# A change to a kernel

A Trainium2 kernel in Tile. Each change is traced through the code before it is run; then its result is given, and at the end why.

## The inputs

From the reference program:

~~~python
D_MODEL = 1024
BATCH = 1
SEQ = 512
DEPTH = 2
GRID_W = 64
CTX_LEN = 256
N_MIXERS = 2
N_ATTN_LAYERS = (DEPTH + 1) // 2
N_SSM_LAYERS = DEPTH // 2
EPS = 1e-6
HEAD_DIM = 64
N_HEADS = D_MODEL // HEAD_DIM
N_KV_HEADS = N_HEADS // 4
Q_PER_KV = N_HEADS // N_KV_HEADS
Q_DIM = N_HEADS * HEAD_DIM
QKV_DIM = (N_HEADS + 2 * N_KV_HEADS) * HEAD_DIM
WINDOW = 128
BLOCK = 128
ROPE_FREQS = HEAD_DIM // 4
ROPE_BASE = 10000.0
D_INNER = 2 * D_MODEL
SSM_HEAD_DIM = 64
SSM_HEADS = D_INNER // SSM_HEAD_DIM
SSM_GROUPS = 8
HEADS_PER_GROUP = SSM_HEADS // SSM_GROUPS
D_STATE = 128
D_CONV = 3
CHUNK = 128
CONV_DIM = D_INNER + 2 * SSM_GROUPS * D_STATE
IN_PROJ_DIM = D_INNER + CONV_DIM + 2 * SSM_HEADS
D_FF = ((8 * D_MODEL // 3 + 255) // 256) * 256
kernel_name = "hybrid_swa_ssd_diffusion_trunk"
F32 = jnp.float32
_drawn_inputs = setup_inputs
def setup_inputs(seed: int = 0) -> dict:
    key = jax.random.key(seed)
    ks = jax.random.split(key, 24)
    nrm = lambda k, shape, s: jax.random.normal(k, shape, F32) * s
    dt_init = jnp.exp(jax.random.uniform(ks[16], (N_SSM_LAYERS, 2, SSM_HEADS), F32,
                                         minval=math.log(1e-3), maxval=math.log(1e-1)))
    return {
        "x": nrm(ks[0], (BATCH, SEQ, D_MODEL), 1.0),
        "c": nrm(ks[1], (BATCH, D_MODEL), 1.0),
        "ctx": nrm(ks[2], (BATCH, CTX_LEN, D_MODEL), 1.0),
        "c_ctx": nrm(ks[3], (D_MODEL,), 1.0),
        "ada_w": nrm(ks[4], (DEPTH, D_MODEL, 6 * D_MODEL), 0.5 * D_MODEL ** -0.5),
        "ada_b": nrm(ks[5], (DEPTH, 6 * D_MODEL), 0.01),
        "norm_mix_g": 1.0 + nrm(ks[6], (DEPTH, D_MODEL), 0.05),
        "norm_ffn_g": 1.0 + nrm(ks[7], (DEPTH, D_MODEL), 0.05),
        "attn_w_qkv": nrm(ks[8], (N_ATTN_LAYERS, D_MODEL, QKV_DIM), D_MODEL ** -0.5),
        "attn_w_o": nrm(ks[9], (N_ATTN_LAYERS, Q_DIM, D_MODEL), Q_DIM ** -0.5),
        "attn_sinks": nrm(ks[10], (N_ATTN_LAYERS, N_HEADS), 1.0),
        "ssm_w_in": nrm(ks[11], (N_SSM_LAYERS, D_MODEL, IN_PROJ_DIM), D_MODEL ** -0.5),
        "ssm_conv_w": nrm(ks[12], (N_SSM_LAYERS, D_CONV, CONV_DIM), D_CONV ** -0.5),
        "ssm_conv_b": nrm(ks[13], (N_SSM_LAYERS, CONV_DIM), 0.01),
        "ssm_dt_bias": dt_init + jnp.log(-jnp.expm1(-dt_init)),
        "ssm_A_log": jnp.log(jax.random.uniform(ks[14], (N_SSM_LAYERS, 2, SSM_HEADS), F32, minval=1.0, maxval=16.0)),
        "ssm_D": 1.0 + nrm(ks[15], (N_SSM_LAYERS, SSM_HEADS), 0.1),
        "ssm_norm_g": 1.0 + nrm(ks[17], (N_SSM_LAYERS, D_INNER), 0.05),
        "ssm_w_out": nrm(ks[18], (N_SSM_LAYERS, D_INNER, D_MODEL), D_INNER ** -0.5),
        "ffn_w_gate": nrm(ks[19], (DEPTH, D_MODEL, D_FF), D_MODEL ** -0.5),
        "ffn_w_up": nrm(ks[20], (DEPTH, D_MODEL, D_FF), D_MODEL ** -0.5),
        "ffn_w_down": nrm(ks[21], (DEPTH, D_FF, D_MODEL), D_FF ** -0.5),
        "final_norm_g": 1.0 + nrm(ks[22], (D_MODEL,), 0.05),
    }
def setup_inputs(seed=0):
    import zlib
    import numpy as np
    out = dict(_drawn_inputs(seed))
    spreads = {}
    factors = {'ada_b': 3.406,
     'norm_mix_g': 2.797,
     'attn_sinks': 64.0,
     'ssm_conv_b': 8.0,
     'ssm_D': 44.944,
     'ssm_norm_g': 3.928}
    for name, (base, spread) in spreads.items():
        noise = np.random.default_rng([zlib.crc32(name.encode()), seed]).standard_normal(out[name].shape)
        drawn = base * np.exp(spread * noise) if base else spread * noise
        out[name] = __import__('jax').numpy.asarray(drawn.astype(out[name].dtype))
    for name, factor in factors.items():
        out[name] = (out[name] * factor).astype(out[name].dtype)
    return out
~~~

## The kernel

This version passes the check below. Parts that the changes do not touch are left out, as marked.

~~~python
from contextlib import ExitStack
import numpy as np
import concourse.bass as bass
import concourse.tile as tile
from concourse import mybir
from concourse._compat import with_exitstack
F32 = mybir.dt.float32
F32R = mybir.dt.float32r
AF = mybir.ActivationFunctionType
ALU = mybir.AluOpType
AX = mybir.AxisListType
PSUM = bass.MemoryType.PSUM
P = 128
D = 1024
KT = D // P
L = 512
NL = L // P
C = 256
NC_ = C // P
NT = NL + NC_
# ... lines 21 to 26 left out
def shape_consts():
    p = np.arange(P)[:, None]
    f = np.arange(P)[None, :]
    ident = (p == f).astype(np.float32)
# ... lines 31 to 47 left out
        self.nc, self.raw, self.pools = nc, raw, []
# ... lines 49 to 54 left out
        t = self.raw.tile([P, 1024], F32, tag="raw", name=f"raw{self.n}")
# ... lines 56 to 105 left out
def kernel_body(ctx: ExitStack, tc: tile.TileContext, x, c, ctx_in, c_ctx, ada_w, ada_b,
# ... lines 107 to 111 left out
    cp = ctx.enter_context(tc.tile_pool(name="cp", bufs=1))
    raw = ctx.enter_context(tc.tile_pool(name="raw", bufs=4))
    w1 = ctx.enter_context(tc.tile_pool(name="w1", bufs=4, reuse_waits="tile"))
    small = ctx.enter_context(tc.tile_pool(name="small", bufs=4))
    dram = ctx.enter_context(tc.tile_pool(name="dram", bufs=1, space=bass.MemoryType.DRAM))
# ... lines 117 to 119 left out
    w2 = es_w.enter_context(tc.tile_pool(name="w2", bufs=4, reuse_waits="tile"))
# ... lines 121 to 126 left out
    ident = cp.tile([P, P], F32, name="ident")
# ... lines 128 to 134 left out
    a_neg = cp.tile([P, 64], F32, name="a_neg")
# ... lines 136 to 140 left out
    pt = es_k.enter_context(tc.tile_pool(name="ptK", bufs=1, space=PSUM, reuse_waits="tile"))
    pk = es_k.enter_context(tc.tile_pool(name="pkA", bufs=6, space=PSUM, reuse_waits="tile"))
    with tc.tile_pool(name="init", bufs=1) as ip:
# ... lines 144 to 161 left out
        tp = pk.tile([P, 512], F32, tag="kv", name="tpA")
# ... lines 163 to 178 left out
    def ada_steps(layer, ja, jb, ch, pp, slots=None):
        nm = f"{layer}_{ja}_{ch}"
        slots = slots or [(raw, "raw")]
# ... lines 182 to 200 left out
        tp = ps
# ... lines 202 to 205 left out
        for i, j in enumerate((ja, jb)):
# ... lines 207 to 214 left out
            if j in (2, 5) and ch == 3:
# ... lines 216 to 218 left out
                rows = sb[0:16, i * P:(i + 1) * P]
# ... lines 220 to 271 left out
    hp = es_o.enter_context(tc.tile_pool(name="hA", bufs=NT, reuse_waits="tile"))
# ... lines 273 to 280 left out
        def tile(self, shape, dt, tag=None, name=None, bufs=None):
            return self.pool.tile(shape, dt, tag=self.tag, name=name, **self.kw)
# ... lines 283 to 307 left out
        for ta, tb_ in pairs:
# ... lines 309 to 353 left out
    def rope(ps, t, nh, name):
# ... lines 355 to 361 left out
        for s in range(2):
            nc.vector.tensor_tensor(out=v4(t2[:, :n])[:, :, :, s, :], in0=v4(ps[:, :n])[:, :, :, 1 - s, :],
                                    in1=sv[:, :, s, :].unsqueeze(1).broadcast_to([P, nh, 2, 16]), op=ALU.mult)
        nc.gpsimd.tensor_tensor(out=t1[:, :n], in0=t1[:, :n], in1=t2[:, :n], op=ALU.add)
# ... lines 366 to 368 left out
    kth = atp.tile([P, 4, L + C], F32R, name="kth")
    ktl = atp.tile([P, 4, L + C], F32R, name="ktl")
    vt = [None] * NT
    kk_of = {}
    def kv_evac(t):
        ps = kvp[t]
        vt[t] = atp.tile([P, 4, 64], F32, name=f"v_{t}")
        nc.scalar.copy(out=vt[t], in_=ps[:, 256:512].rearrange("p (g d) -> p g d", g=4))
        kf = rope(ps, t, 4, f"k{t}") if t < NL else ps[:, 0:256]
        kf = kf.rearrange("p (g d) -> p g d", g=4).unsqueeze(2).broadcast_to([P, 4, 2, 64])
        kk = kk_of[t] = late.tile([P, 2, 4, 2, 64], F32R, tag="pr", name=f"kk_{t}", bufs=6)
        nc.scalar.copy(out=kk[:, 0], in_=kf)
        nc.vector.tensor_tensor(out=kk[:, 1], in0=kf, in1=kk[:, 0].bitcast(F32), op=ALU.subtract)
    def k_turn(t, pools):
        k0 = (t - NL) * P if t >= NL else C + t * P
        for i, dst in enumerate((kth, ktl)):
            tp = pools[i].tile([P, 512], F32R, tag="t", name=f"ktp_{t}_{i}")
            for g in range(4):
                nc.tensor.transpose(tp[:, g * P:(g + 1) * P], kk_of[t][:, i, g], identr)
            nc.scalar.copy(out=dst[:, :, k0:k0 + P], in_=tp.rearrange("p (g k) -> p g k", g=4).bitcast(F32))
    qT, qhl, qps = {}, {}, {}
    def q_gemm(w, k, pool):
        t, b = work[w]
        if k == 0:
            qps[w] = pool.tile([P, 512], F32, tag="g", name=f"q_{t}_{b}")
# ... lines 394 to 396 left out
    def q_evac(w):
# ... lines 398 to 402 left out
        nc.scalar.copy(out=q[:, :, 0, :], in_=qf)
        nc.vector.tensor_tensor(out=q[:, :, 1, :], in0=qf, in1=q[:, :, 0, :].bitcast(F32), op=ALU.subtract)
    def q_turn(w, i):
# ... lines 406 to 408 left out
        tp = pt.tile([P, 512], F32R, tag="t", name=f"qtp_{t}_{b}_{i}")
        for r in range(4):
            nc.tensor.transpose(tp[:, r * P:(r + 1) * P], qhl[w][:, 4 * i + r], identr)
        nc.scalar.copy(out=qT[t, b][:, 4 * i:4 * i + 4, :], in_=tp.rearrange("p (g k) -> p g k", g=4).bitcast(F32))
# ... lines 413 to 431 left out
    pt = es_a.enter_context(tc.tile_pool(name="ptA", bufs=3, space=PSUM, reuse_waits="tile"))
# ... lines 433 to 435 left out
    oh, ol = [None] * NT, [None] * NT
# ... lines 437 to 439 left out
    def scores(t, b, h0, nh):
# ... lines 441 to 449 left out
        if t >= NL:
            S = psS.tile([P, 1024], F32, tag="S", name=f"S_{nm}")
            for r in range(nh):
                for i, kk in enumerate((kth, ktl)):
                    nc.tensor.matmul(S[:, r * C:(r + 1) * C], lhsT=q[:, h0 + r, :], rhs=kk[:, g, 0:C], start=i == 0, stop=i == 1)
            sv = S.rearrange("p (r n) -> p r n", r=nh)
            nc.vector.tensor_reduce(out=mx, in_=sv, axis=AX.X, op=ALU.max)
            nc.scalar.copy(out=pr[:, :, :n], in_=sv)
            yield
        for r in range(nh if t < NL else 0):
            S = psS.tile([P, 1024], F32, tag="S", name=f"S_{nm}_{r}")
            pv = pr[:, r, :n]
            for i, kk in enumerate((kth, ktl)):
                nc.tensor.matmul(S[:, 256:512], lhsT=q[:, h0 + r, :], rhs=kk[:, g, 0:C], start=i == 0, stop=i == 1)
                nc.tensor.matmul(S[:, 512:512 + n - C], lhsT=q[:, h0 + r, :],
                                 rhs=kk[:, g, C + k_lo * P:C + (k_hi + 1) * P], start=i == 0, stop=i == 1)
# ... lines 466 to 470 left out
            nc.vector.tensor_tensor_reduce(out=pv, in0=sv, in1=mk, scale=1.0, scalar=-3e38,
                                           op0=ALU.add, op1=ALU.max, accum_out=mx[:, r:r + 1])
            if r == 0:
                yield
# ... lines 475 to 477 left out
        yield
    def weights(t, b, h0, nh):
# ... lines 480 to 484 left out
        for r in range(nh):
            pv = pr[:, r, :n + 1]
            nc.scalar.activation(out=pv, in_=pv, func=AF.Exp, bias=neg[:, r:r + 1], scale=0.125, accum_out=den[:, r:r + 1])
        nc.vector.reciprocal(out=rin, in_=den)
# ... lines 489 to 492 left out
    def evac(dst, src):
        nc.scalar.copy(out=dst, in_=src)
    def values(t, b, h0, nh):
# ... lines 496 to 501 left out
        def turn(k0):
            kts = keys[k0:k0 + 4 // nh]
            m = w * len(kts)
            tp = pt.tile([P, 512], F32, tag="t", name=f"ptp_{nm}_{k0}")
            for a in range(len(kts)):
                for r in range(nh):
                    nc.tensor.transpose(tp[:, a * w + r * P:a * w + (r + 1) * P], pr[:, r, (k0 + a) * P:(k0 + a + 1) * P], ident)
            ph = late.tile([P, 512], F32, tag="ph", name=f"ph_{nm}_{k0}", bufs=3)
            evac(ph[:, :m], tp[:, :m])
            turned.append(ph)
        def use(k0):
# ... lines 513 to 519 left out
            for a, kt in enumerate(keys[k0:k0 + 4 // nh]):
# ... lines 521 to 524 left out
            if k0 + 4 // nh >= len(keys) and (h0 + nh) % 4 == 0:
                pov = po.pop((t, g))[:, 0:2 * P].rearrange("p (a q) -> p a q", a=2)
                nc.scalar.copy(out=oh[t][:, 2 * g:2 * g + 2, :], in_=pov)
# ... lines 528 to 532 left out
    for w, (t, b) in enumerate(work):
# ... lines 534 to 553 left out
    def filler(i, share):
        need = max([(p_ + 1) / (f_[0] - i) if f_[0] > i else 99 for p_, f_ in enumerate(fill)] or [0])
        owed[0] += need * share
        while owed[0] >= 0.5:
            k_ = next((k for k, f_ in enumerate(fill) if f_[1] <= i), None)
# ... lines 559 to 584 left out
    for i, u in enumerate(seq):
# ... lines 586 to 616 left out
    pools["nrm"] = es_n.enter_context(tc.tile_pool(name="nrm0", bufs=2, side="right", reuse_waits="tile"))
    es_b = ExitStack()
    tb = es_b.enter_context(tc.tile_pool(name="tB", bufs=2, reuse_waits="tile"))
    pm = ctx.enter_context(tc.tile_pool(name="pm", bufs=2, space=PSUM, reuse_waits="tile"))
    psum = {k: PP(pm, k) for k in "abcd"}
    x_mid = dram.tile([NT, P, D], F32, name="x_mid")
    def h_tiles(name, ctx_too=True):
        hr, hc = pools["hr"], pools["hc"]
        r = [hr.tile([P, KT, L], F32R, tag="lat_hi", name=f"{name}_lh"), hr.tile([P, KT, L], F32R, tag="lat_lo", name=f"{name}_ll")]
        if ctx_too:
            r += [hc.tile([P, KT, C], F32R, tag="ctx_hi", name=f"{name}_ch"), hc.tile([P, KT, C], F32R, tag="ctx_lo", name=f"{name}_cl")]
# ... lines 628 to 640 left out
    def add_gated(xt, ps, gate, hf, tmp, name):
# ... lines 642 to 644 left out
        nc.gpsimd.tensor_tensor(out=xt[:, sl], in0=xt[:, sl], in1=g, op=ALU.add)
    class Blocks:
# ... lines 647 to 655 left out
        def put(self, j, ks, src):
            hi, lo = [x_[:, ks] for x_ in self.f[j]]
            nc.scalar.copy(out=hi, in_=src)
            nc.vector.tensor_tensor(out=lo, in0=src, in1=hi.bitcast(F32), op=ALU.subtract)
        def factors(self, more, tmp):
# ... lines 661 to 663 left out
            for i in range(2):
                ks = slice(2 * i, 2 * i + 2)
                b11, b12, b21, b22 = tmp[i], *tmp[2:]
                for e, (t_, b) in enumerate(((b11, q[0, 0]), (b12, q[0, 1]), (b22, q[1, 1]), (b21, q[1, 0]))):
                    eng = nc.gpsimd if e < 2 else nc.vector
                    eng.tensor_tensor(out=t_, in0=b[0][:, ks].bitcast(F32), in1=b[1][:, ks].bitcast(F32), op=ALU.add)
# ... lines 670 to 684 left out
    for t, hf in [(t, hf) for t in (4, 0, 1, 5) for hf in range(2)] + [(t, hf) for hf in range(2) for t in (2, 3)]:
# ... lines 686 to 689 left out
        ps = psum["ab"[hf]].tile([P, 512], F32, name=f"wo_{t}_{hf}")
# ... lines 691 to 704 left out
    w2 = es_w.enter_context(tc.tile_pool(name="w2f", bufs=2, reuse_waits="tile"))
    W.pools = [w1, w1, w2]
    W.at = 2
    slots = [(raw, "raw"), (raw, "raw"), (w1, "whi"), (w2, "wlo")]
    def ffn(layer, h, extra, acc, xt, gate, es, sections, order, between, up_done, finish, mid):
# ... lines 710 to 712 left out
        bufs = 2 + max(sections)
# ... lines 714 to 718 left out
        def parts(a, m):
            r = pair(F32R, m)
            for (ah, al), (_, u_) in zip(r, a):
                nc.scalar.copy(out=ah, in_=u_)
                (nc.vector if (layer, m) in ((0, 18), (1, 20)) else nc.gpsimd).tensor_tensor(out=al, in0=u_, in1=ah.bitcast(F32), op=ALU.subtract)
            return r
        def up_first():
            a = pair(F32, "f0")
            us = [[[x_.rearrange("p (k n) -> p k n", k=KT) for x_ in W.split(src(w, m))] for w in (ffn_gate, ffn_up)] for m in range(2)]
            for e in range(8):
                y_, x_, i = e // 4, e // 2 % 2, e % 2
                ps = psum["ad"[e % 2]].tile([P, 512], F32, name=f"p_{layer}_{y_}_{x_}_{i}")[:, 0:nh]
                wh, wl = us[x_][i]
# ... lines 732 to 738 left out
                g_, u_ = [t_[:, q[y_]] for t_ in a[x_]]
# ... lines 740 to 746 left out
        def up_strassen(m):
# ... lines 748 to 750 left out
            for e, (i, j) in enumerate(seq):
                (c11, c12), (c21, c22) = [[a[x_][i][:, s_] for s_ in q] for x_ in range(2)]
                ps = psum["ac"[e % 2]].tile([P, 512], F32, name=f"p_{layer}_{m}_{i}_{j}")[:, 0:nh]
# ... lines 754 to 758 left out
                if j == 1:
                    nc.scalar.copy(out=c12, in_=ps)
                for to, other in {1: (), 2: ((c11, c12),), 6: ((c12, c12),), 7: ((c21, c12),), 5: ((c12, c12), (c22, c21)), 3: ((c12, c12),),
                                  4: ((c21, c21),)}[j]:
                    nc.vector.tensor_tensor(out=to, in0=ps, in1=other, op=ALU.add)
            for x_, (g_, u_) in enumerate(a):
                nc.scalar.activation(out=g_, in_=g_, func=AF.Silu)
                (nc.vector if x_ else nc.gpsimd).tensor_tensor(out=u_, in0=u_, in1=g_, op=ALU.mult)
            return parts(a, m)
        m0 = 0
        for si, size in enumerate(sections):
# ... lines 770 to 777 left out
            wd = [W.split(ffn_down[layer][m * P:(m + 1) * P, :].unsqueeze(1)) for m in ms]
# ... lines 779 to 782 left out
            def down(t, hf, i0, i1):
                if i0 == 0:
                    pd[t, hf] = psum["bd"[hf]].tile([P, 512], F32, name=f"pd_{layer}_{si}_{t}_{hf}")
# ... lines 786 to 792 left out
            for t, hf in groups:
# ... lines 794 to 798 left out
                elif si == 0:
                    nc.scalar.copy(out=acc[t][:, sl], in_=ps)
                else:
                    nc.vector.tensor_tensor(out=acc[t][:, sl], in0=ps, in1=acc[t][:, sl], op=ALU.add)
# ... lines 803 to 806 left out
    for t in range(NT):
# ... lines 808 to 811 left out
    def ada_between(m):
        if m == 4:
            G2.extend(load_gate(0, 5, 2))
        if m == 18:
            for e, t in enumerate((4, 5, 0, 1, 2, 3)):
                r = raw.tile([P, D], F32, tag="raw", name=f"xr_{t}")
                nc.sync.dma_start(out=r, in_=x_mid[t])
                nc.gpsimd.tensor_tensor(out=xt[t], in0=xt[t], in1=G2[0 if t < NL else 1], op=ALU.mult)
                nc.vector.tensor_tensor(out=xt[t], in0=xt[t], in1=r, op=ALU.add)
        if m in [1,3,5,7,9,11,13,15,17,19] and chunks:
            ada_chunk(*chunks.pop(0), psum["d"], slots)
# ... lines 823 to 834 left out
    def up_done():
        es_t.close()
        es_q.close()
        pools["hr"] = ctx.enter_context(tc.tile_pool(name="hR", bufs=1, side="right", reuse_waits="tile"))
        pools["gt"] = ctx.enter_context(tc.tile_pool(name="gt", bufs=2, side="right", reuse_waits="tile"))
        pools["hc"] = es_h.enter_context(tc.tile_pool(name="hC", bufs=1, side="right", reuse_waits="tile"))
        pools["nrm"] = es_n1.enter_context(tc.tile_pool(name="nrm", bufs=2, side="right", reuse_waits="tile"))
        es_m[0] = on_pe()
    es_h, es_n1 = ExitStack(), ExitStack()
    hD = []
    def first_norm(t, hf, ps, tf):
# ... lines 846 to 848 left out
        if not hD:
            hD.extend(h_tiles("hD"))
        turn_oldest(keep=1)
        for k_ in LA[t]:
            if k_ == "n":
                steps.append(ada_steps(*chunks.pop(0), psum["d"], slots))
# ... lines 855 to 857 left out
        norm_later(xt[t], 0 if t < NL else 1, 1, 0, h_slice(hD, t), f"l1_{t}")
# ... lines 859 to 870 left out
    ENGINES = [mybir.EngineType.PE, mybir.EngineType.DVE, mybir.EngineType.Activation, mybir.EngineType.Pool, mybir.EngineType.SP]
    sc = es_s.enter_context(tc.tile_pool(name="sc", bufs=1, reuse_waits="tile"))
    y_mid = dram.tile([NL, P, DIN], F32, name="y_mid")
    scst = sc.tile([P, 5 * P], F32, name="scst")
    nc.scalar.dma_start(out=scst, in_=ssm_c)
    tri = [scst[:, i * P:(i + 1) * P] for i in range(5)]
    dskip = sc.tile([P, 32], F32, name="dskip")
    nc.scalar.dma_start(out=dskip, in_=ssm_D[0].partition_broadcast(P))
    dtb = sc.tile([64, 1], F32, name="dtb")
    nc.scalar.dma_start(out=dtb, in_=dt_bias[0].rearrange("d h -> (d h)").unsqueeze(1))
    dt = sc.tile([P, NT, 64], F32, name="dt")
    cum = sc.tile([P, NL, 64], F32, name="cum")
    ecum = sc.tile([P, NL, 64], F32, name="ecum")
    dtw = sc.tile([P, NT, 64], F32, name="dtw")
    dec = sc.tile([P, NL, 64], F32, name="dec")
    cum_rows = dram.tile([2, 32, L], F32, name="cum_rows")
    sp = es_s.enter_context(tc.tile_pool(name="sp", bufs=2, reuse_waits="tile"))
    def dt_steps():
        r_ = W.load(w_in[0][:, 6144:6208].rearrange("(k p) n -> p k n", p=P))[:, 0:512]
        yield
        wh, wl = [sp.tile([P, 512], F32R, tag="w", name=f"dt_w{i}") for i in range(2)]
        nc.scalar.copy(out=wh, in_=r_)
        nc.vector.tensor_tensor(out=wl, in0=r_, in1=wh.bitcast(F32), op=ALU.subtract)
        ta = sp.tile([P, 2048], F32, tag="H", name="dt_a", bufs=1)
        tb_ = sp.tile([P, 1024], F32, tag="y", name="dt_b", bufs=1)
        m = NT * 64
# ... lines 897 to 932 stand in the diff
        for d in range(2):
# ... lines 934 to 952 stand in the diff
            cs_ = slice(32 * d, 32 * d + 32)
            nc.tensor.matmul(pev[:, 0:NL, cs_], lhsT=tri[2 + d], rhs=da[:, 0:NL, cs_], start=True, stop=True)
            for u in range(2):
                t = NL + u
                far = u == d
# ... lines 958 to 964 stand in the diff
            self.ap, self.k = ap, k
        def load(self):
            self.raw = W.load(self.ap)
        def hi(self):
            W.at += W.at % 2
            self.h, self.l = W.slot(), W.slot()
            nc.scalar.copy(out=self.h, in_=self.raw)
        def lo(self):
            nc.vector.tensor_tensor(out=self.l, in0=self.raw, in1=self.h.bitcast(F32), op=ALU.subtract)
            self.h, self.l = [x_.rearrange("p (k n) -> p k n", k=self.k) for x_ in (self.h, self.l)]
    banks = {"ac": "ab", "bd": "d"}
    turn_of = {"ac": 0, "bd": 0}
    def bank(kind, name):
        turn_of[kind] += 1
        tags = banks[kind]
        return psum[tags[turn_of[kind] % len(tags)]].tile([P, 512], F32, name=name)
    def group(g):
        r, st, steps = {}, {}, {}
        def new(name, shape, **kw):
            r[name] = sp.tile(shape, F32, tag=name, name=f"{name}_{g}", **kw)
        def step(name):
            def add(f):
                steps[name] = f
                return f
            return add
# ... lines 990 to 1002 left out
        def product(n, unit, ctx_part, f, dst, rows):
            w = C if ctx_part else L
            hs = hD[2:4] if ctx_part else hD[0:2]
            u_ = units[unit]
            def piece(i):
                if i == 0:
                    st["p" + n] = bank("ac", f"p{n}_{g}")
                for k in (range(4 * i, 4 * i + 4) if ctx_part else range(2 * i, 2 * i + 2)):
                    mm3(st["p" + n][:, :w], u_.h[:, k, :], u_.l[:, k, :], hs[0][:, k, :], hs[1][:, k, :], k == 0, k == KT - 1)
# ... lines 1012 to 1014 left out
            def _():
                st["f" + n] = dst()
                nc.scalar.activation(out=st["f" + n], in_=st["p" + n][:, :w], func=AF.Identity, bias=conv_bias[:, f:f + 1],
                                     scale=conv_taps[1][:, f:f + 1])
            @step(f"T1_{n}")
            def _():
                o = st["f" + n]
                nc.vector.scalar_tensor_tensor(out=o[:, 1:w], in0=st["p" + n][:, 0:w - 1], scalar=conv_taps[0][:, f:f + 1], in1=o[:, 1:w],
                                               op0=ALU.mult, op1=ALU.add)
            @step(f"T2_{n}")
            def _():
                o = st["f" + n]
                nc.vector.scalar_tensor_tensor(out=o[:, 0:w - 1], in0=st["p" + n][:, 1:w], scalar=conv_taps[2][:, f:f + 1], in1=o[:, 0:w - 1],
                                               op0=ALU.mult, op1=ALU.add)
# ... lines 1029 to 1031 left out
            if rows is None:
                return
            @step(f"t_{n}")
            def _():
                st["t" + n] = bank("bd", f"t{n}_{g}")
                for t in range(w // P):
                    nc.tensor.transpose(st["t" + n][:, t * P:(t + 1) * P], st["f" + n][:, t * P:(t + 1) * P], ident)
            @step(f"e_{n}")
            def _():
                nc.scalar.copy(out=rows(), in_=st["t" + n][:, 0:w].rearrange("p (t f) -> p t f", f=P))
        for i in range(2):
            cols = slice(i * P, (i + 1) * P)
            product(f"x{i}", f"x{i}", False, 2 * g + i, lambda i=i: sp.tile([P, L], F32, tag="xf", name=f"xf_{g}_{i}"),
                    lambda cols=cols: xt()[:, :, cols])
            product(f"k{i}", f"x{i}", True, 2 * g + i, lambda i=i: sp.tile([P, C], F32, tag="xcf", name=f"xcf_{g}_{i}", bufs=3),
                    lambda cols=cols: xc()[:, :, cols])
        product("b", "b", False, 16 + g, lambda: get("B", [P, L]), lambda: get("bt", [P, NL, P]))
        product("bc", "b", True, 16 + g, lambda: sp.tile([P, C], F32, tag="xcf", name=f"bcf_{g}", bufs=3), lambda: get("bc", [P, NC_, P]))
        product("c", "c", False, 24 + g, lambda: get("C", [P, L]), None)
        def z_piece(t, i):
            if i == 0:
                st["z", t] = bank("ac", f"pz_{g}_{t}")
            hh_, hl_ = h_slice(hD, t)
# ... lines 1055 to 1061 left out
        def bc64(ap):
            return ap.unsqueeze(2).broadcast_to([P, 4, 64])
# ... lines 1064 to 1066 left out
        def _():
            ps = st["cb"] = bank("bd", f"cb_ps_{g}")
            for t in range(NL):
                nc.tensor.matmul(ps[:, t * P:(t + 1) * P], lhsT=r["B"][:, t * P:(t + 1) * P], rhs=r["C"][:, t * P:(t + 1) * P],
                                 start=True, stop=True)
        def masked(d):
            r[f"cb{d}"] = sp.tile([P, NL, P], F32, tag=f"cb{d}", name=f"cb_{g}_{d}", bufs=1)
            nc.vector.tensor_tensor(out=r[f"cb{d}"], in0=st["cb"].rearrange("p (t i) -> p t i", t=NL),
                                    in1=tri[d].unsqueeze(1).broadcast_to([P, NL, P]), op=ALU.mult)
        def head(h):
            col = 4 * g + h
            hs = slice(h * 64, h * 64 + 64)
            @step(f"R_{h}")
            def _():
                st["R", h] = sp.tile([P, 2, NL, P], F32, tag="R", name=f"R_{g}_{h}", bufs=RB)
                nc.sync.dma_start(out=st["R", h].rearrange("p d t i -> p d (t i)"), in_=cum_rows[:, col, :].partition_broadcast(P))
            @step(f"SU_{h}")
            def _():
                e = st["R", h][:, 0]
                nc.vector.tensor_tensor(out=e, in0=e, in1=cum[:, :, col:col + 1].broadcast_to([P, NL, P]), op=ALU.subtract)
            @step(f"ST_{h}")
            def _():
                R = st["R", h]
                for t in range(NL):
                    nc.vector.scalar_tensor_tensor(out=R[:, 0, t, :], in0=R[:, 1, t, :], scalar=cum[:, t, 32 + col:33 + col], in1=R[:, 0, t, :],
                                                   op0=ALU.subtract, op1=ALU.min)
            @step(f"X_{h}")
            def _():
                e = st["R", h][:, 0]
                nc.scalar.activation(out=e, in_=e, func=AF.Exp)
            @step(f"WM_{h}")
            def _():
                st["w", h] = sp.tile([P, NL, P], F32, tag="w", name=f"w_{g}_{h}")
                nc.gpsimd.tensor_tensor(out=st["w", h], in0=r["cb0"], in1=dt[:, 0:NL, col:col + 1].broadcast_to([P, NL, P]), op=ALU.mult)
            @step(f"WS_{h}")
            def _():
                w = st["w", h]
                for t in range(NL):
                    nc.vector.scalar_tensor_tensor(out=w[:, t, :], in0=r["cb1"][:, t, :], scalar=dt[:, t, 32 + col:33 + col],
                                                   in1=w[:, t, :], op0=ALU.mult, op1=ALU.add)
# ... lines 1107 to 1110 left out
            def _():
                py = st["py", h] = bank("bd", f"py_{g}_{h}")[:, 0:256].rearrange("p (t f) -> p t f", t=NL)
                for t in range(NL):
                    nc.tensor.matmul(py[:, t, :], lhsT=st["w", h][:, t, :], rhs=r["xt"][:, t, hs], start=True, stop=True)
            @step(f"Y_{h}")
            def _():
                y = get("y", [P, NL, 4, 64], bufs=1)
                nc.vector.scalar_tensor_tensor(out=y[:, :, h, :], in0=r["xt"][:, :, hs], scalar=dskip[:, col:col + 1], in1=st["py", h],
                                               op0=ALU.mult, op1=ALU.add)
# ... lines 1120 to 1129 left out
        def ctx_state(d):
            H = get("H", [P, NL, 2, 256], bufs=1)
            nc.scalar.copy(out=H[:, (NL - 1) * d, d, :], in_=st["hc"][:, 256 * d:256 * d + 256])
# ... lines 1133 to 1143 left out
        def decayed(t, d):
            nc.gpsimd.tensor_tensor(out=heads_of(r["H"][:, t + 1 - 2 * d, d, :]), in0=heads_of(r["H"][:, t, d, :]),
                                    in1=bc64(dec[:, t, 32 * d + 4 * g:32 * d + 4 * g + 4]), op=ALU.mult)
        def advanced(t, d):
            dst = r["H"][:, t + 1 - 2 * d, d, :]
            nc.vector.tensor_tensor(out=dst, in0=st["s", t][:, 256 * d:256 * d + 256], in1=dst, op=ALU.add)
        def output(t):
            @step(f"po_{t}")
            def _():
                po = st["po", t] = bank("bd", f"po_{g}_{t}")
                nc.tensor.matmul(po, lhsT=r["C"][:, t * P:(t + 1) * P], rhs=r["H"][:, t].rearrange("p d f -> p (d f)"), start=True, stop=True)
            @step(f"YO_{t}")
            def _():
                yo = st["yo", t] = sp.tile([P, 2, 4, 64], F32, tag="yo", name=f"yo_{g}_{t}")
                ev = ecum[:, t, :].rearrange("p (d c) -> p d c", d=2)[:, :, 4 * g:4 * g + 4].unsqueeze(3).broadcast_to([P, 2, 4, 64])
                nc.vector.tensor_tensor(out=yo, in0=st["po", t].rearrange("p (d h f) -> p d h f", d=2, h=4), in1=ev, op=ALU.mult)
            @step(f"ya_{t}")
            def _():
                yo = st["yo", t]
                nc.gpsimd.tensor_tensor(out=yo[:, 0], in0=yo[:, 0], in1=yo[:, 1], op=ALU.add)
            @step(f"yb_{t}")
            def _():
                yt = r["y"][:, t]
                nc.gpsimd.tensor_tensor(out=yt, in0=yt, in1=st["yo", t][:, 0], op=ALU.add)
# ... lines 1168 to 1176 left out
            def _():
                ss = st["ss", t]
                nc.gpsimd.tensor_scalar(out=ss, in0=ss, scalar1=1.0 / 256, scalar2=EPS, op0=ALU.mult, op1=ALU.add)
# ... lines 1180 to 1194 left out
        steps |= {f"w_{t}": lambda t=t: weighted(r["xt"][:, t, :], t, (0, 1), ("v", t)) for t in (1, 2)} | {"w_03": weigh_outer}
        steps |= {f"st_{t}": lambda t=t: inner(t) for t in (1, 2)} | {"st_03": outer}
        for t, d in ((0, 0), (1, 0), (2, 0), (1, 1), (2, 1), (3, 1)):
            steps |= {f"p_{t}{d}": lambda t=t, d=d: decayed(t, d), f"a_{t}{d}": lambda t=t, d=d: advanced(t, d)}
        return steps
    PERIOD = 55.0
    PLACES = [{n: float(v) for n, v in zip(s_.split()[0::2], s_.split()[1::2])} for s_ in ("""
# ... lines 1202 to 1220 left out
    def do(name, g):
# ... lines 1222 to 1227 left out
    def y_transposed(half, t, dst, pool, banks):
        for q in range(2):
# ... lines 1230 to 1232 left out
            tp = psum[banks].tile([P, 512], F32, name=f"yT_{half}_{t}_{q}")
            for i in range(4):
                nc.tensor.transpose(tp[:, i * P:(i + 1) * P], yr[:, i * P:(i + 1) * P], ident)
            tv = tp.rearrange("p (k n) -> p k n", k=4)
            dh, dl = [x_[:, 4 * q:4 * q + 4, t * P:(t + 1) * P] for x_ in dst]
            nc.scalar.copy(out=dh, in_=tv)
# ... lines 1239 to 1242 left out
    def wout_gemm(half, hf, t, units, src, bank, tmp):
        ps = psum[bank].tile([P, 512], F32, name=f"so_{half}_{t}_{hf}")
# ... lines 1245 to 1256 left out
    class GainUnit(Unit):
# ... lines 1258 to 1260 left out
        def hi(self):
            W.at += W.at % 2
            self.h, self.l = [W.slot().rearrange("p (k n) -> p k n", k=2) for _ in range(2)]
            self.raw = self.raw.rearrange("p (k n) -> p k n", k=2)
            for i in range(2):
                nc.scalar.activation(out=self.h[:, i], in_=self.raw[:, i], func=AF.Copy, scale=self.gain[:, i:i + 1])
# ... lines 1267 to 1270 left out
    def y_load(t):
        if t % 2:
            yr[t] = [sp.tile([P, 512], F32, tag="xf", name=f"yr_{t}_{q}") for q in range(2)]
        else:
            v_ = sp.tile([P, NL, 256], F32, tag="xt" if t == 0 else "z", name=f"yr_{t}").rearrange("p n f -> p (n f)")
            yr[t] = [v_[:, 0:512], v_[:, 512:1024]]
        for q in range(2):
            nc.sync.dma_start(out=yr[t][q], in_=y_mid[t][:, q * 512:(q + 1) * 512])
    def y_turn(t):
        for q in range(2):
            tp = bank("ac", f"yT_0_{t}_{q}")
            for i in range(4):
                nc.tensor.transpose(tp[:, i * P:(i + 1) * P], yr[t][q][:, i * P:(i + 1) * P], ident)
            yr[t][q] = tp
    def y_parts(t):
        if not yA:
            yA.extend(h_tiles("yA", False))
        for q in range(2):
            tv = yr[t][q].rearrange("p (k n) -> p k n", k=4)
            dh, dl = [x_[:, 4 * q:4 * q + 4, t * P:(t + 1) * P] for x_ in yA]
            nc.scalar.copy(out=dh, in_=tv)
# ... lines 1292 to 1299 left out
    def output_projection():
        base = G * PERIOD
        at = sorted(base + v_ for n, v_ in PLACES[0].items() if n[:2] == "g_")
        r = [(base - 9, lambda: G1.extend(load_gate(1, 2, 1)))] + [(base - 8, lambda t=t: y_load(t)) for t in range(3)]
        r += [(at[0], xs_later)]
        todo = [("T", t) for t in range(NL)] + [(0, t, kk) for kk in range(4) for t in range(NL)] + [(1, t, kk) for kk in range(4) for t in range(2)]
        spread = zip(at, todo)
        for i, (x_, f_) in enumerate(spread):
            if f_[0] == "T":
                r += [(x_, lambda t=f_[1]: y_turn(t)), (x_ + 0.2, lambda t=f_[1]: y_parts(t))]
                if f_[1] == 1:
                    r += [(x_ + 0.1, lambda: y_load(3))]
                continue
            hf, t, kk = f_
            r += [(x_, lambda f_=f_: so_piece(*f_))]
            if kk == 3:
                r += [(x_ + 1.0, lambda t=t, hf=hf: add_gated(xt[t], so[hf, t], G1[0], hf, PP(sp, "xc"), f"so_0_{t}_{hf}"))]
            if hf == 0 and t == 3:
                u_ = un[1, kk] = GainUnit(1, kk)
                r += [(x_ - 4, u_.load), (x_ + 0.1, u_.hi), (x_ + 1.0, u_.lo)]
        for kk, n in enumerate(("x0", "x1", "b", "c")):
            u_ = un[0, kk] = GainUnit(0, kk)
            r += [(base + PLACES[0][f"{s_}_{n}"], f_) for s_, f_ in (("L", u_.load), ("H", u_.hi), ("D", u_.lo))]
        return r
    todo = []
    def at(x_, f, *a):
        todo.append((x_, lambda: f(*a)))
    def unit_at(n, load, hi, lo):
        for s_, x_ in zip("LHD", (load, hi, lo)):
            at(x_, do, f"{s_}_{n}", 0)
    def product_at(n, x_, conv=None, turn=None):
        m = 4 if n in ("x0", "x1", "b", "c") else 2
        for i in range(m):
            at(x_ + 1.4 * i, do, f"g_{n}_{i}", 0)
        x_ += 1.4 * m
        if n[0] == "z":
            at(x_ + 0.3, do, f"z_{n[1]}", 0)
            return
        conv = conv or x_ + 0.3
        turn = turn or conv + 4.3
        for s_, x_ in (("A", conv), ("T1", conv + 0.9), ("T2", conv + 1.7), ("S", conv + 2.7), ("t", turn), ("e", turn + 0.6)):
            at(x_, do, f"{s_}_{n}", 0)
    unit_at("x0", -12, -4, -3)
    unit_at("x1", -11.5, -2.5, -1.5)
    unit_at("z0", -11, -1, 0.2)
    unit_at("z1", -10.5, 1.5, 2.5)
    unit_at("b", -1, 33.1, 34.2)
    unit_at("c", 1, 38.9, 40.0)
    for n, x_ in (("z0", 6.4), ("z1", 9.2), ("z2", 16.0), ("z3", 24.6), ("x0", 27.4), ("x1", 33.0), ("b", 38.8), ("c", 44.4), ("bc", 50.0)):
        product_at(n, x_)
    product_at("k0", 0, 8.0, 15.6)
    product_at("k1", 2.8, 9.0, 15.7)
# ... lines 1352 to 1368 stand in the diff
    todo += [(place(i, n, g), lambda n=n, g=g: do(n, g)) for g in range(G) for i in range(2) for n in PLACES[i]
             if g or i and n[:2] != "R_"]
    todo += output_projection()
    with tc.manual_schedule(engines=set(ENGINES)):
        for x_, f_ in sorted(todo, key=lambda x_: x_[0]):
            if x_ > PERIOD:
                banks |= {"ac": "ac", "bd": "bd"}
            f_()
    lag.clear()
    assert not any(groups.values())
    un = [None, [u_ for (hf, _), u_ in un.items() if hf]]
    un[1] = [(u_.h.rearrange("p k n -> p (k n)"), u_.l.rearrange("p k n -> p (k n)")) for u_ in un[1]]
    es_s.close()
    es_w = ExitStack()
    w2 = es_w.enter_context(tc.tile_pool(name="w2b", bufs=4, reuse_waits="tile"))
    W.pools = [w1, w2]
    hx = es_w.enter_context(tc.tile_pool(name="hX", bufs=1, reuse_waits="tile"))
    es_y = ExitStack()
    yp = es_y.enter_context(tc.tile_pool(name="yT", bufs=1, reuse_waits="tile"))
    ty = es_y.enter_context(tc.tile_pool(name="tY", bufs=2, reuse_waits="tile"))
    yB = [yp.tile([P, KT, L], F32R, name=f"yB_{n}") for n in range(2)]
    for t in range(NL):
        y_transposed(1, t, yB, PP(ty, "yr"), "d")
    for t in range(2, NL):
        wout_gemm(0, 1, t, un[1], yA, "a", ty)
    units = [wout_units(1, hf) for hf in range(2)]
    hv = [x_.rearrange("p k n -> p (k n)").rearrange("p (j k n) -> j p k n", j=4, k=4) for x_ in h_tiles("hF", False)]
    hF = Blocks([[0, 1], [2, 3]], [[x_[j] for x_ in hv] for j in range(4)])
# ... lines 1397 to 1408 left out
    def finish(t, hf, ps, tf):
# ... lines 1410 to 1414 left out
        nc.vector.tensor_tensor(out=xt[t][:, sl], in0=xt[t][:, sl], in1=o[:, sl], op=ALU.add)
        nc.scalar.activation(out=o[:, sl], in_=xt[t][:, sl], func=AF.Square, accum_out=ss[:, hf:hf + 1])
        nc.gpsimd.tensor_scalar(out=ss[:, hf:hf + 1], in0=ss[:, hf:hf + 1], scalar1=1.0 / D, scalar2=ss[:, 0:1] if hf else EPS,
                                op0=ALU.mult, op1=ALU.add)
# ... lines 1419 to 1434 left out
    def more1():
# ... lines 1436 to 1439 left out
        return [[hx.tile([P, 4, L // 2], F32R, name=f"hF_{i}{e}") for e in "hl"] for i in range(4, 7)], tmp
    def settle(m):
        if m == 18:
            for t in range(NL):
                nc.gpsimd.tensor_tensor(out=ys[t], in0=ys[t], in1=G2[0], op=ALU.mult)
                nc.vector.tensor_tensor(out=xt[t], in0=xt[t], in1=ys[t], op=ALU.add)
# ... lines 1446 to 1453 left out
def kernel(**inputs):
    import concourse.bacc as bacc
    from concourse.bass_utils import run_bass_kernel_spmd
# ... lines 1457 to 1463 left out
    args.append(nc.dram_tensor("out_0_dram", (1, L, D), F32, kind="ExternalOutput").ap())
# ... lines 1465 to 1468 left out
~~~

## The check

Each version is built for the chip and then run in the instruction-level simulator with its race detector on. The run must end, and the outputs must be finite and agree with the reference within bounds. A version can fail by a data race, a semaphore race, a deadlock, NaN or inf, wrong values, a read of memory that it has not written, or a refusal by the build. The simulator fills memory that was never written with NaN and refuses most reads of bytes that still belong to an earlier tile. Tile gives a tile its slot at its first write; tiles of one tag take their slots in the order in which the code first writes them, while other ready work may be reordered; a deadlock over slots is found when the kernel is built. The race detector takes semaphore waits and drains, with what follows from them, as order. Queue order serves between TensorE's matmuls and transposes, except in the row-tile case below; on another engine it does not order a compute instruction's write after an earlier compute instruction's read, whatever the distance. It also counts as data races, when nothing orders them, two engines on one PSUM bank and 32-partition quadrant, reads included; two matmuls from different row tiles of one tiling mode into one bank and quadrant; and two Pool instructions in which different Q7 cores both read or both write the same 16 partitions, the cores being counted from each operand's start partition. A wait on an engine's compute instruction covers its earlier compute instructions. Most reads of SBUF or PSUM bytes last written under another tensor's name are refused, padding included.

## Change 1, to the kernel above

~~~diff
--- before.py
+++ after.py
@@ -897,36 +897,39 @@
         raw_dt = ta[0:64, 0:L + C]
         xv, e, w = [ta[:, L + C + i * m:L + C + i * m + m] for i in range(3)]
         w2, q = tb_[:, 0:m], tb_[:, m:2 * m]
-        for n, hs, off in ((C, hD[2:4], L), (L, hD[0:2], 0)):
-            yield
+        dtf = dt.rearrange("p t c -> p (t c)")
+        da = e.rearrange("p (t c) -> p t c", t=NT)
+        def sizes(ts, hs):
+            n, off = len(ts) * P, ts[0] * P
             ps = psum["a"].tile([P, 512], F32, name=f"dt_{n}")
             for k in range(KT):
                 mm3(ps[0:64, :n], wh[:, k * 64:(k + 1) * 64], wl[:, k * 64:(k + 1) * 64], hs[0][:, k, :], hs[1][:, k, :], k == 0, k == KT - 1)
             nc.vector.tensor_scalar(out=raw_dt[:, off:off + n], in0=ps[0:64, :n], scalar1=dtb, scalar2=None, op0=ALU.add)
-        yield
-        tp = psum["d"].tile([P, 512], F32, name="dtT")
-        for t in range(NT):
-            nc.tensor.transpose(tp[:, t * 64:(t + 1) * 64], raw_dt[:, t * P:(t + 1) * P], ident[0:64, 0:64])
-        nc.vector.tensor_copy(out=xv, in_=tp[:, :m])
-        nc.vector.scalar_tensor_tensor(out=e, in0=xv, scalar=-1.0, in1=xv, op0=ALU.mult, op1=ALU.max)
-        nc.scalar.activation(out=e, in_=e, func=AF.Exp, scale=-1.0)
-        nc.vector.tensor_scalar(out=xv, in0=xv, scalar1=0.0, scalar2=None, op0=ALU.max)
-        yield
-        nc.vector.tensor_scalar(out=w, in0=e, scalar1=2.0, scalar2=None, op0=ALU.add)
-        nc.vector.reciprocal(out=w, in_=w)
-        yield
-        nc.vector.tensor_tensor(out=w, in0=w, in1=e, op=ALU.mult)
-        nc.vector.tensor_tensor(out=w2, in0=w, in1=w, op=ALU.mult)
-        nc.vector.tensor_scalar(out=q, in0=w2, scalar1=1.0 / 17.0, scalar2=None, op0=ALU.mult)
-        for d in (15, 13, 11, 9, 7, 5, 3):
-            if d == 9:
-                yield
-            nc.vector.scalar_tensor_tensor(out=q, in0=q, scalar=1.0 / d, in1=w2, op0=ALU.add, op1=ALU.mult)
-        nc.vector.scalar_tensor_tensor(out=q, in0=q, scalar=1.0, in1=w, op0=ALU.add, op1=ALU.mult)
-        dtf = dt.rearrange("p t c -> p (t c)")
-        nc.vector.scalar_tensor_tensor(out=dtf, in0=q, scalar=2.0, in1=xv, op0=ALU.mult, op1=ALU.add)
-        da = e.rearrange("p (t c) -> p t c", t=NT)
-        nc.vector.tensor_tensor(out=da, in0=dt, in1=a_neg.unsqueeze(1).broadcast_to([P, NT, 64]), op=ALU.mult)
+            yield
+            tp = psum["d"].tile([P, 512], F32, name=f"dtT_{n}")
+            for i, t in enumerate(ts):
+                nc.tensor.transpose(tp[:, i * 64:(i + 1) * 64], raw_dt[:, t * P:(t + 1) * P], ident[0:64, 0:64])
+            x_, e_, w_, v_, q_, d_ = [a_[:, 64 * ts[0]:64 * ts[-1] + 64] for a_ in (xv, e, w, w2, q, dtf)]
+            nc.vector.tensor_copy(out=x_, in_=tp[:, :n // 2])
+            nc.vector.scalar_tensor_tensor(out=e_, in0=x_, scalar=-1.0, in1=x_, op0=ALU.mult, op1=ALU.max)
+            nc.scalar.activation(out=e_, in_=e_, func=AF.Exp, scale=-1.0)
+            nc.vector.tensor_scalar(out=x_, in0=x_, scalar1=0.0, scalar2=None, op0=ALU.max)
+            yield
+            nc.vector.tensor_scalar(out=w_, in0=e_, scalar1=2.0, scalar2=None, op0=ALU.add)
+            nc.vector.reciprocal(out=w_, in_=w_)
+            nc.vector.tensor_tensor(out=w_, in0=w_, in1=e_, op=ALU.mult)
+            nc.vector.tensor_tensor(out=v_, in0=w_, in1=w_, op=ALU.mult)
+            nc.vector.tensor_scalar(out=q_, in0=v_, scalar1=1.0 / 17.0, scalar2=None, op0=ALU.mult)
+            yield
+            for d in (15, 13, 11, 9, 7, 5, 3):
+                nc.vector.scalar_tensor_tensor(out=q_, in0=q_, scalar=1.0 / d, in1=v_, op0=ALU.add, op1=ALU.mult)
+            nc.vector.scalar_tensor_tensor(out=q_, in0=q_, scalar=1.0, in1=w_, op0=ALU.add, op1=ALU.mult)
+            nc.vector.scalar_tensor_tensor(out=d_, in0=q_, scalar=2.0, in1=x_, op0=ALU.mult, op1=ALU.add)
+            nc.vector.tensor_tensor(out=da[:, ts[0]:ts[-1] + 1, :], in0=dt[:, ts[0]:ts[-1] + 1, :],
+                                    in1=a_neg.unsqueeze(1).broadcast_to([P, len(ts), 64]), op=ALU.mult)
+        for ts, hs in ((range(NL, NT), hD[2:4]), (range(NL), hD[0:2])):
+            yield
+            yield from sizes(ts, hs)
         yield
         pc = psum["c"].tile([P, 512], F32, name="cum_ps")
         pcv = pc[:, 0:256].rearrange("p (t c) -> p t c", t=NL)
@@ -934,19 +937,8 @@
             cs_ = slice(32 * d, 32 * d + 32)
             nc.tensor.matmul(pcv[:, :, cs_], lhsT=tri[d], rhs=da[:, 0:NL, cs_], start=True, stop=True)
         nc.scalar.copy(out=cum, in_=pcv)
-        ptot = psum["c"].tile([P, 512], F32, name="tot_ps")
-        ptv = ptot[:, 0:256].rearrange("p (t c) -> p t c", t=NL)
+        ptv = pc[:, 256:512].rearrange("p (t c) -> p t c", t=NL)
         nc.tensor.matmul(ptv, lhsT=tri[4], rhs=da[:, 0:NL, :], start=True, stop=True)
-        yield
-        ct = psum["d"].tile([P, 512], F32, name="cumT")
-        for t in range(NL):
-            nc.tensor.transpose(ct[0:64, t * P:(t + 1) * P], cum[:, t, :], ident)
-        rows = ta[0:64, 0:L]
-        nc.scalar.copy(out=rows, in_=ct[0:64, :])
-        nc.sync.dma_start(out=cum_rows.rearrange("d h n -> (d h) n"), in_=rows)
-        nc.scalar.activation(out=ecum, in_=pcv, func=AF.Exp)
-        nc.scalar.activation(out=dec, in_=ptv, func=AF.Exp)
-        yield
         pe = psum["c"].tile([P, 512], F32, name="end_ps")
         pev = pe[:, 0:384].rearrange("p (t c) -> p t c", t=NT)
         for d in range(2):
@@ -958,7 +950,17 @@
                 nc.tensor.matmul(pev[:, t, cs_], lhsT=tri[2 + d], rhs=da[:, t, cs_], start=True, stop=not far)
                 if far:
                     nc.tensor.matmul(pev[:, t, cs_], lhsT=tri[4], rhs=da[:, NL + 1 - u, cs_], start=False, stop=True)
+        yield
+        ct = psum["d"].tile([P, 512], F32, name="cumT")
+        for t in range(NL):
+            nc.tensor.transpose(ct[0:64, t * P:(t + 1) * P], cum[:, t, :], ident)
+        rows = ta[0:64, 0:L]
+        nc.scalar.copy(out=rows, in_=ct[0:64, :])
+        nc.sync.dma_start(out=cum_rows.rearrange("d h n -> (d h) n"), in_=rows)
         nc.scalar.activation(out=dtw, in_=pev, func=AF.Exp)
+        nc.scalar.activation(out=ecum, in_=pcv, func=AF.Exp)
+        nc.scalar.activation(out=dec, in_=ptv, func=AF.Exp)
+        yield
         nc.vector.tensor_tensor(out=dtw, in0=dtw, in1=dt, op=ALU.mult)
     class Unit:
         def __init__(self, ap, k):
@@ -1352,17 +1354,17 @@
     for i, x_ in enumerate((4.0, 5.65, 12.0, 12.4)):
         at(x_, lambda i=i: next(lag[i // 2], None))
     dts = dt_steps()
-    for x_ in (-0.8, 3.5, 12.8, 19.0, 26.2, 29.4, 33.4, 37.6, 44.5, 46.5, 49.5):
+    for x_ in (-0.8, 3.5, 12.8, 16.4, 18.0, 18.1, 19.0, 25.9, 28.0, 29.5, 38.7, 40.1, 41.5):
         at(x_, lambda: next(dts, None))
     for h in (2, 3, 1, 0):
-        at(48.0, do, f"R_{h}", 0)
+        at(42.0, do, f"R_{h}", 0)
     def delay(n, g):
-        return (12.0, 7.0, 3.0, 0.0)[min(max(g - (n[:2] == "R_"), 0), 3)]
+        return (8.0, 5.0, 2.0, 0.0)[min(max(g - (n[:2] == "R_"), 0), 3)]
     def place(i, n, g):
         if g == G - 1 and n[:2] == "z_":
             return g * PERIOD + PLACES[0][f"g_z{n[2]}_1"] + 2
         if g == 0 and n[:2] in ("SU", "ST"):
-            return max(PLACES[i][n] + delay(n, 0), 58 + 0.01 * PLACES[i][n])
+            return max(PLACES[i][n] + delay(n, 0), 52 + 0.01 * PLACES[i][n])
         if g == 1 and n == "L_b":
             return 35.0
         return g * PERIOD + PLACES[i][n] + (delay(n, g) if i else 0)
~~~

### Trace

1. Hunks in order.
- Hunk 1: the dt computation becomes a nested generator `sizes(ts, hs)`, run for the context tiles (4, 5) and then the latent tiles (0 to 3). It touches `ta` (tag "H"), `tb_` (tag "y"), `dt`, and PSUM tags "a" and "d".
- Hunk 2: `ptot` goes away. Its result moves to `pc[:, 256:512]` (tag "c"), and the `pe` matmuls move ahead of the yield.
- Hunk 3: the `cumT` block and its DMA move after the `pe` matmuls. The `dtw` exponent comes before those of `ecum` and `dec`, and a yield precedes the last multiply.
- Hunk 4: 13 call times replace 11, `R_` of group 0 moves from 48 to 42, the delays become 8, 5, 2, 0, and the SU/ST floor drops from 58 to 52.

2. Generator calls. The yields are one after the load, then 1 + 3 for each part (8 in all), then one before `pc`, one before `ct` and one before the last multiply. That makes 12, so 13 calls are needed. The list -0.8, 3.5, 12.8, 16.4, 18.0, 18.1, 19.0, 25.9, 28.0, 29.5, 38.7, 40.1, 41.5 has 13 entries. The old code had 10 yields and 11 entries. The last line therefore does run.

3. Placement. The calls fall as follows:
- 3.5: split of the weights.
- 12.8: context gemm.
- 16.4, 18.0, 18.1: context elementwise work.
- 19.0: latent gemm.
- 25.9, 28.0, 29.5: latent elementwise work.
- 38.7: sums.
- 40.1: rows and exponents.
- 41.5: product.

Both gemms keep their old times, 12.8 and 19.0, so their reads of `hD` and their use of tag "a" keep their places. Each `dt_{n}` tile is written and read within one call.

4. Indices of the context part. `n, off = len(ts) * P, ts[0] * P` gives 256 and 512, and `raw_dt` is 768 wide, so columns 512:768 fit. The slice `64 * ts[0]:64 * ts[-1] + 64` is 256:384, which is 128 wide. `tp[:, :n // 2]` is 128 wide, filled by i = 0 and 1. For the latent part, n = 512, off = 0, the slice is 0:256, and `tp[:, :256]` is filled by i = 0..3. In `ta` the three areas start at 768, 1152 and 1536 and end at 1920, below 2048. `tb_` uses 768 of 1024 columns.

5. Could the second pass spoil the first? The context `da` sits in `e[:, 256:384]`, while the latent pass writes `e[:, 0:256]`, `xv` 0:256 and so on. `dtf` slices match `dt[:, 4:6]` and `dt[:, 0:4]`. `da[:, ts[0]:ts[-1] + 1, :]` has 2 and then 4 tiles, matching `len(ts)` in the broadcast. The polynomial runs all seven constants without a break, so the same arithmetic results. Nothing overlaps.

6. Names. Inside `sizes`, `w2` and `q` are the generator's views of `tb_`; `wh`, `wl` and `raw_dt` are set before the first call. `dtT_256` and `dtT_512` have separate names. Nothing is left unbound.

7. Slots of tag "d" (`bufs=2`). Before 55 all "bd" tiles go to "d". `t_k0` at 15.6 and `t_k1` at 15.7 take both slots, and `e_k0` at 16.2 and `e_k1` at 16.3 read them. `dtT_256` at 16.4 follows both reads in the written order, which `manual_schedule` keeps on each engine. At 25.9 the printed neighbours are z and x products, whose gemms use the "ac" banks. At 40.1, x0 was turned at 37.6 and read at 38.2, and x1 turns only at 43.2. Each dt tile is written and read inside one call, so it holds no slot across another user. No cycle appears there.

8. Slots of tag "c". Old code had three tiles, with `pe` after the reads of `pc`. New code has `pc` and `pe` only, both live together until 40.1, on two slots. The printed users before 55 take "a", "b" or "d". It fits.

9. Does the `ptv` matmul into the bank of `pcv` lose data? `start=True` clears bits, not data, over the 2 KiB bank, per the Trainium skill's PSUM page. Both `pcv` matmuls are complete with `stop=True` and nothing accumulates onto them later, so their values stay. The far sums with `start=False` are in `pe`, another bank, each directly after its own `start=True` on the same columns.

10. Bank conflict? `nc.scalar.copy(out=cum, in_=pcv)` reads the bank that the `tri[4]` matmul then writes. The same page counts this as a collision if they overlap in time, even at other columns. Both are accesses of the one tile `pc`, and same-bank pairs of two engines within a tensor are serialised by the framework. The matmul thus waits for the copy, and the copy waits only on earlier matmuls, so there is neither a race nor a cycle.

11. `rows = ta[0:64, 0:L]` overwrites `raw_dt`. Its readers, the transposes at 25.9, are earlier accesses of the same tile and are tracked. `ct` reads `cum`, written at 38.7. `cum_rows` is stored at 40.1 and first loaded by `R_` at 42.0. That order holds.

12. Consumers. `cum`, `ecum`, `dec` and `dtw` were ready at 44.5, 46.5, 46.5 and 49.5; now they are ready at 38.7, 40.1, 40.1 and 41.5, at least 5.8 earlier. Group-0 steps placed by the delay alone move only 4 earlier. The SU/ST floor moves 6 earlier and still lies above 42.0 and 41.5.

13. Can X of group 0 come before ST? ST sits at max(P+8, 52+0.01P) and X at P_X+8. The old order needed P_X + 12 > 58 + 0.01P, so P_X > 46 + 0.01P. The new one needs P_X > 44 + 0.01P, which is weaker. SU before ST stays monotone.

14. Reuse between groups. For tags with `bufs=1` ("y", "H", `cb0`, `cb1`), the delay differences shrink from 5, 4, 3 to 3, 3, 2, so the next group's write moves later relative to the last read. `R_` of group g+1 has the same delay as the readers of group g both before and after (12/12 now 8/8, 7/7 now 5/5, 3/3 now 2/2). Those orders are kept.

15. Inputs of group 0 at the shifted times. `S_c` ends the C product at 53.0 and `e_bc` is at 58.0, and neither has moved, while `cb` and the context state come 4 earlier. The PLACES values are left out, so the margin cannot be computed. Bank holdings of delayed steps against undelayed products also depend on those values. Group 3 and later already run with delay 0 beside products of their own group, which makes a delay of 8 unlikely to be too small, though group 0's products are placed separately.

16. Tags "w", "H" and "y" held by dt work: last used at 19.0, 40.1 and 29.5. Group 0's `WM` and `Y` need the C and B products and `ctx_state` needs the context B product, all finished around 50 or later, so the temporaries are released earlier in order.

17. Weighing. No printed line gives a fault. The riskiest new access is the `tri[4]` matmul into the bank of `pcv`, closed by both being views of `pc` and by the bits-only clear. What remains is the shift by 4 of group 0 against unseen places, where a slot deadlock or a step ahead of its input is possible but not shown. The forecast is a pass.

Verdict before the run: it passes the check (chance of passing: 80 in 100).

### Result

The version passed the check.

## Why change 1 passed

A near version deadlocked:

~~~text
DeadlockException: Deadlock detected!
Tile raw95_9584 (needed by I-9585, InstDMACopy from kernel.py::58) is waiting for a slot of tag 'raw' of pool 'raw' (bufs=4); all of that tag's slots are held by raw90_9151, raw92_9169, raw93_9384, raw94_9536.
Tile dtT_256_9361 (needed by I-9362, InstMatmult from kernel.py::911) is waiting for a slot of tag 'd' of pool 'pm' (bufs=2); all of that tag's slots are held by tk0_0_9355, tk1_0_9358.
If the tiles on a line above must be live at the same time, raise bufs= for their tag or give some of them another tag.
  line 1467, in kernel: with tile.TileContext(nc, schedule_with_timeline_sim=True) as tc:
~~~

From that version to this one:

~~~diff
--- before.py
+++ after.py
@@ -1355,5 +1355,5 @@
         at(x_, lambda i=i: next(lag[i // 2], None))
     dts = dt_steps()
-    for x_ in (-0.8, 3.5, 12.8, 15.8, 18.0, 18.1, 19.0, 25.9, 28.0, 29.5, 38.7, 40.1, 41.5):
+    for x_ in (-0.8, 3.5, 12.8, 16.4, 18.0, 18.1, 19.0, 25.9, 28.0, 29.5, 38.7, 40.1, 41.5):
         at(x_, lambda: next(dts, None))
     for h in (2, 3, 1, 0):
~~~

The easiest place to break was the first transpose of the context part, on tag "d" with `bufs=2`. `product_at("k0", 0, 8.0, 15.6)` and `product_at("k1", 2.8, 9.0, 15.7)` write their turned tiles at 15.6 and 15.7, and `e_k0` and `e_k1` read them at 16.2 and 16.3 (`turn + 0.6`). Between 15.7 and 16.2 both slots are held.

The fourth `next(dts, None)` allocates `dtT_{n}` from `psum["d"]`. In the near version it stood at 15.8. Inside `tc.manual_schedule` each engine keeps its written order, and the `dtT_256` matmul was written ahead of the two copies that free the slots. The same call also puts the `AF.Exp` activation, which depends on that matmul through `tp`, ahead of those copies on the scalar engine, so the slot waited on work behind its own user. The message names this: `dtT_256_9361` waits for tag 'd', held by `tk0_0_9355` and `tk1_0_9358`. The `raw95_9584` line is likely a consequence; the message does not link the two.

At 16.4 the call follows both copies. The later users also fit: `dtT_512` at 25.9 has no turned tile beside it, and `cumT` at 40.1 lies between x0's read at 38.2 and x1's turn at 43.2. The deciding rule, that a new tile needs a slot whose readers do not stand, in an engine's fixed order, behind work that depends on the new tile, comes from the code and the message. The near version gave no program.

On a chip. No chip run of this version is shown, and a pass in the simulator leaves that open.

The trace in hindsight. The forecast was right. Step 7 decided it: it set 16.4 against the turns at 15.6 and 15.7 and the reads at 16.2 and 16.3, the margin that the near version lacked. Step 2's recount of 12 yields and 13 calls supports it, since the fourth call is the one that takes the slot. Steps 13 and 14 compare only old and new delays and floors; step 15 rested on left-out PLACES values, and its "unlikely to be too small" was a guess; the pass settles for this build and check that the 4-unit shift, the 52 floor and the shorter delays neither starve a slot nor run a step ahead of its input.

To carry over. When a hand-ordered schedule moves a call that allocates from a two-slot PSUM tag, list each other tile of that tag with its write and last-read times, and check that a slot's last read precedes the call.
